# A change to a kernel

A Trainium2 kernel in raw Bass. Each change is traced through the code before it is run; then its result is given, and at the end why.

## The inputs

From the reference program:

~~~python
D_MODEL = 1024
BATCH = 1
SEQ = 512
DEPTH = 2
N_MIXERS = 2
HEAD_DIM = 128
N_MAIN_HEADS = 12
N_MEM_HEADS = 4
N_MEM = 256
INNER = (N_MAIN_HEADS + N_MEM_HEADS) * HEAD_DIM
MAIN_W = N_MAIN_HEADS * HEAD_DIM
MEM_W = N_MEM_HEADS * HEAD_DIM
RET_KEY_DIM = HEAD_DIM // 2
BLOCK_Q = 128
RET_CHUNK = 128
ROPE_BASE = 10000.0
EPS = 1e-6
NEG = -1e30
FOX_IN = 3 * MAIN_W + N_MAIN_HEADS + MEM_W + INNER
RET_IN = 2 * N_MAIN_HEADS * RET_KEY_DIM + MAIN_W + MEM_W + INNER
N_FOX = len(range(0, DEPTH, N_MIXERS))
N_RET = len(range(1, DEPTH, N_MIXERS))
DEPTH_2 = 1
CHUNK = 64
CONV_A_GROUPS = 8
CONV_A_GROUP_DIM = D_MODEL // 16
CONV_A_DIM = CONV_A_GROUPS * CONV_A_GROUP_DIM
CONV_A_WIDTH = 3
DN_HEADS = 4
DN_HEAD_DIM = D_MODEL // 8
DN_DIM = DN_HEADS * DN_HEAD_DIM
DN_CONV_WIDTH = 4
MIX_DIM = CONV_A_DIM + DN_DIM
IN_PROJ_DIM = 3 * CONV_A_DIM + 4 * DN_DIM + 2 * DN_HEADS
N_GROUPS = 4
EXPERTS_PER_GROUP = 8
N_EXPERTS = N_GROUPS * EXPERTS_PER_GROUP
TOP_K = 2
def setup_inputs(seed=0):
    out = dict(first_inputs(seed))
    for name, value in second_inputs(seed + 1).items():
        if name != "x":
            out[name + "_2"] = value
    return out
def setup_inputs(seed=0):
    import zlib
    import numpy as np
    out = dict(_drawn_inputs(seed))
    spreads = {}
    factors = {'mem_norm_g': 6.966}
    for name, (base, spread) in spreads.items():
        noise = np.random.default_rng([zlib.crc32(name.encode()), seed]).standard_normal(out[name].shape)
        drawn = base * np.exp(spread * noise) if base else spread * noise
        out[name] = __import__('jax').numpy.asarray(drawn.astype(out[name].dtype))
    for name, factor in factors.items():
        out[name] = (out[name] * factor).astype(out[name].dtype)
    return out
~~~

## The kernel

This version passes the check below. Parts that the changes do not touch are left out, as marked.

~~~python
import concourse.bass as bass
from concourse import mybir
from contextlib import ExitStack
F32 = mybir.dt.float32
F32R = mybir.dt.float32r
I32 = mybir.dt.int32
ALU = mybir.AluOpType
ACT = mybir.ActivationFunctionType
AX = mybir.AxisListType
P = 128
S = 512
D = 1024
NT = S // P
KD = D // P
# ... lines 15 to 17 left out
MAIN_W, MEM_W = NMAIN * HD, NMEM * HD
INNER = MAIN_W + MEM_W
NEG = -1e30
# ... lines 21 to 25 left out
C_END = C_LVL + NLVL * P
V_DNCONV, V_ACONV, V_ANORM, V_DNNORM, V_END = 0, 48, 60, 64, 65
N_F, N_BA, N_R, N_END = 0, 12, 20, 56
PANEL = 2048
RAW, SPLIT = 2, 3
NG, EPG = 4, 8
NE = NG * EPG
FF = 512
# ... lines 34 to 40 stand in the diff
def panel_order():
    order = []
    for e in range(NE + 1):
# ... lines 44 to 117 left out
def panel_weights(pn, g):
    L, kind = pn["layer"], pn["kind"]
    if kind == "o":
        r0 = MAIN_W + 256 * pn["g"] if pn["g"] < 2 else 256 * (pn["g"] - 2)
# ... lines 122 to 146 left out
def packed_panel(np, pn, g):
    rows = panel_weights(pn, g)
    return np.concatenate([np.concatenate(r, axis=1) if isinstance(r, list) else r for r in rows], axis=1)
def program(nc, A, out):
# ... lines 151 to 202 left out
    with ExitStack() as ctx:
        top = [16512]
        def at(name, shape, dt=F32, offset=None):
            size = 4
            for n in shape[1:]:
                size *= n
            if offset is None:
                offset = top[0]
                top[0] += (size + 31) // 32 * 32
            t = nc.alloc_sbuf_tensor_at(name, shape, dt, offset=offset)
            return t, offset
        cst, _ = at("cst", [P, C_END])
        x, _ = at("x", [P, NT, D])
        gbc, o_gbc = at("gbc", [P, D])
        rope, _ = at("rope", [P, 2, S], offset=o_gbc)
        wn_raw, _ = at("wn_raw", [P, KD, N_END])
        wn_hi, _ = at("wn_hi", [P, KD, N_END], F32R)
        wn_lo, _ = at("wn_lo", [P, KD, N_END], F32R)
        st_, _ = at("stats", [P, 256])
        w_hi, o_w = at("w_hi", [P, SPLIT, PANEL], F32R)
        w_lo, _ = at("w_lo", [P, SPLIT, PANEL], F32R)
        w_raw, _ = at("w_raw", [P, RAW, PANEL])
        hT_hi, o_hT = at("hT_hi", [P, KD, S], F32R)
        hT_lo, _ = at("hT_lo", [P, KD, S], F32R)
        aux, o_aux = at("aux", [P, 2, 2, S])
        gbx, _ = at("gbx", [P, D], offset=o_aux)
        junk, _ = at("junk", [P, D], offset=o_hT + 24576)
        qT, o_q = at("qT", [P, 2, 2, S])
        kT, _ = at("kT", [P, 2, 2, S])
        v, _ = at("v", [P, 2, NT, 256])
        mT_hi, _ = at("mT_hi", [P, KD, NM], F32R, offset=o_q)
        mT_lo, _ = at("mT_lo", [P, KD, NM], F32R, offset=o_q + 4 * KD * NM)
        zs, o_z = at("zs", [P, 2, 2, S])
        kvS, _ = at("kvS", [P, 2 * NMEM * NM], offset=o_z)
        oT_hi, _ = at("oT_hi", [P, 2, 2, S], F32R)
        oT_lo, _ = at("oT_lo", [P, 2, 2, S], F32R)
        kmT, _ = at("kmT", [P, NMEM, NM])
        vm, _ = at("vm", [P, 2, MEM_W])
        sc1, _ = at("sc1", [P, 4 * NM], offset=top[0] - 8192)
        sc1_b, _ = at("sc1_b", [P, NM], offset=top[0] - 4096)
        sc, o_s = at("sc", [P, 2, S])
        pT, _ = at("pT", [P, 2, S])
        og, _ = at("og", [P, S])
        tz, _ = at("tz", [P, S])
        assert top[0] + 2048 <= nc.sbuf_usable_end
        negc, _ = at("negc", [NMAIN, S], offset=top[0])
        xn, _ = at("xn", [P, 2, D], offset=o_s)
        sq, o_sq = at("sq", [P, S], offset=o_s + 4096)
        rt, _ = at("rt", [P, S], offset=top[0])
        gbr = aux[:].rearrange("p a b s -> p (a b) s")
        gq, _ = at("gq", [P, 4, S], offset=o_q)
        gk, _ = at("gk", [P, 4, S], offset=o_q + 8192)
        gv, _ = at("gv", [P, 4, S], offset=o_q + 16384)
        gz, _ = at("gz", [P, 4, S], offset=o_q + 24576)
        ya_hi, _ = at("ya_hi", [P, 4, S], F32R, offset=o_q + 32768)
        ya_lo, _ = at("ya_lo", [P, 4, S], F32R, offset=o_q + 40960)
        o_f = o_q + 49152
        hb, _ = at("hb", [P, 2, S], offset=o_f)
        sg, _ = at("sg", [P, 2, 520], offset=o_f + 4096)
        tz2, _ = at("tz2", [P, S], offset=o_f + 8256)
        sq2, _ = at("sq2", [P, 4, S], offset=o_f + 10304)
        gT, _ = at("gT", [4, S], offset=o_f)
        vn, _ = at("vn", [P, 4, S], offset=o_f)
        kg, _ = at("kg", [P, 4, S], offset=o_f + 8192)
        kd = gv
        dt_, _ = at("dt", [P, S], offset=o_f + 16384)
        dT, _ = at("dT", [P, S], offset=o_f + 18432)
        dt2, _ = at("dt2", [P, S], offset=o_hT + 16384)
        dT2, _ = at("dT2", [P, S], offset=o_hT + 18432)
        dts, dTs = (dt_, dt2), (dT, dT2)
        bt, _ = at("bt", [P, 2, S], offset=o_gbc)
        bt2, _ = at("bt2", [P, 2, S], offset=o_f + 16384)
# ... lines 275 to 280 stand in the diff
        U, _ = at("U", [P, 4, S], offset=o_hT + 16384)
        LT, _ = at("LT", [P, 4, S], offset=o_hT + 24576)
        nw, iT, ob = T_, LT, gk
        SS, _ = at("SS", [P, 2, S], offset=o_hT + 16384)
        vnw, _ = at("vnw", [P, 2, S], offset=o_hT + 16384 + 4096)
        yb_hi, _ = at("yb_hi", [P, 4, S], F32R, offset=o_hT)
        yb_lo, _ = at("yb_lo", [P, 4, S], F32R, offset=o_hT + 8192)
        vecs = st_[:, 140:140 + V_END]
# ... lines 289 to 297 stand in the diff
        mT, _ = at("mT", [P, 2, 256], offset=o_hT + 6144)
# ... lines 299 to 307 stand in the diff
        junk_r, _ = at("junk_r", [P, D], offset=o_s + 8192)
        def xn_t(n, t):
            return xn[:, t % 2, :] if t < 2 or n == 3 else xn_b[:, t - 2, :]
        def tile_bank(n, t, hf):
            return PB[(2 * t + hf) % 4 if n == 3 else 2 + hf]
# ... lines 313 to 322 stand in the diff
            fld[name] = rb[:, c0:c0 + NT * n].rearrange("p (t n) -> p t n", t=NT)
            c0 += NT * n
        def col(n):
            nonlocal c0
            c0 += n
            return rb[:, c0 - n:c0]
        gmx, gpm, m0, m1, gp, de, gsum = [col(4) for _ in range(7)]
        rk, ovk, ek, qk_, blk, tq = [col(8) for _ in range(6)]
        cnt, ovc, ovi, ove = [col(32) for _ in range(4)]
# ... lines 332 to 338 stand in the diff
        nea = gs[:, 192:196]
        ngn = gs[:, 196:212]
        logf = st_[:, 0:48]
# ... lines 342 to 351 left out
        PJ = [ctx.enter_context(nc.psum_tensor(f"PJ{i}", [P, D], F32)) for i in range(2)]
        PB = [ctx.enter_context(nc.psum_tensor(f"PB{i}", [P, S], F32)) for i in range(4)]
        PS, PT, PO = PB[0:2], PB[2], PB[3]
        def sem(name):
            return ctx.enter_context(nc.semaphore(name))
# ... lines 357 to 416 left out
                             "g_tup")]
        g_nmm, g_nw, g_imm, g_iT, g_eg, g_qd, g_vmm, g_vne, g_omm, g_oe, g_smm, g_se = [
            sem(n) for n in ("g_nmm", "g_nw", "g_imm", "g_iT", "g_eg", "g_qd", "g_vmm", "g_vne", "g_omm", "g_oe",
# ... lines 420 to 426 stand in the diff
        (r_mm, r_g, r_e, r_E, r_rk, r_dst, r_ov, r_tab, r_sc, r_ix, r_i2, r_set) = [
            sem(n) for n in ("r_mm", "r_g", "r_e", "r_E", "r_rk", "r_dst", "r_ov", "r_tab", "r_sc",
                             "r_ix", "r_i2", "r_set")]
# ... lines 430 to 438 stand in the diff
        v_ch = sem("v_ch")
        def ret_first(k):
            return k - 4 * units[k]["h"] - units[k]["i"]
# ... lines 442 to 456 left out
        def gain_wait(eng, n):
            eng.wait_ge(s_gain, 16 * n)
# ... lines 459 to 461 left out
        gains_before = [1, 1, 1, 2, 3, 3, 4, 5]
# ... lines 463 to 467 left out
        def _(sp):
            sp.dma_start(xn[:], A["mem"].rearrange("(t p) d -> p t d", p=P)).then_inc(s_mem, 16)
            sp.dma_start(cst[:], A["cst"]).then_inc(s_cst, 16)
            sp.dma_start(x[:], A["x"].rearrange("(t p) d -> p t d", p=P)).then_inc(s_x, 16)
            kv_back = [n for n, pn in enumerate(panels) if pn["layer"] == 1][0]
            for n, pn in enumerate(panels):
                if n == kv_back:
                    sp.wait_ge(v_done, 16)
                    sp.wait_ge(s_kv, 16)
# ... lines 477 to 480 left out
                if n == 1:
                    sp.dma_start(wn_raw[:], A["wn"].rearrange("(k p) n -> p k n", p=P)).then_inc(s_const, 16)
                    sp.dma_start(fb, A["rows"].broadcast_to([P, 20])).then_inc(s_const, 16)
                    sp.dma_start(vecs, A["vecs"]).then_inc(s_const, 16)
                    sp.dma_start(rowc, A["rowc"].broadcast_to([P, R_END])).then_inc(s_const, 16)
                if n >= RAW:
                    sp.wait_ge(hi_done, pieces[n - RAW])
                    sp.wait_ge(lo_done, pieces[n - RAW])
                sp.dma_start(w_raw[:, n % RAW, :], A["w_all"][n]).then_inc(raw_full[n % RAW], 16)
            def load_panel(e, j, n, full):
                one = slice(e, e + 1) if isinstance(e, int) else bass.ds(e, 1)
                sp.dma_start(m_slot(n), A["w_moe"][one, j].rearrange("o p n -> p (o n)")).then_inc(full, 16)
            sp.wait_ge(y_fin, 4)
            sp.wait_ge(mm_done, gdn_step)
            for n, (e, j) in enumerate(PANELS):
                if n == 5:
                    sp.wait_ge(mm_done, o2_first + 8)
                if n == 6:
# ... lines 499 to 504 stand in the diff
            sp.wait_ge(r_ov, 1)
            with sp.register("sp_nov") as r:
                sp.reg_load(r, ov[0:1, NOV:NOV + 1])
                with sp.If(sp.snap(r) > 0):
                    sp.wait_ge(m_mm, len(PANELS))
                    for b in range(NOV):
                        with sp.register(f"sp_e{b}") as re:
                            sp.reg_load(re, ov[0:1, b:b + 1])
                            e = nc.s_assert_within(sp.snap(re), 0, NE - 1)
                            for j in range(6):
                                if b:
                                    sp.wait_ge(m_mm, len(PANELS) + 2 * b - (j < 4))
                                load_panel(e, j, j, m_full[j])
            for t in range(NT):
                sp.wait_ge(s_x1, 5 + t)
                sp.dma_start(out[0, t * P:(t + 1) * P, :], x[:, t, :]).then_inc(s_out, 16)
            sp.wait_ge(s_out, 64)
# ... lines 522 to 526 left out
        def _(pool):
            pool.dma_start(gbc[:], A["gains"][2:3, :].broadcast_to([P, D])).then_inc(s_gain, 16)
            for L in range(2):
                if L == 1:
                    pool.wait_ge(s_read, 56)
                pool.dma_start(gbx[:], A["gains"][L:L + 1, :].broadcast_to([P, D])).then_inc(s_gx, 16)
# ... lines 533 to 536 left out
                else:
                    pool.wait_ge(n_xn, tiles_before[4])
                    pool.dma_start(rope[:], A["rope"].rearrange("a p s -> p a s")).then_inc(s_gain, 16)
# ... lines 540 to 548 left out
            pool.dma_start(gbc[:], A["gains"][6:7, :].broadcast_to([P, D])).then_inc(s_gain, 16)
            pool.wait_ge(s_read, NUNIT)
            pool.dma_start(gbx[:], A["gains"][3:4, :].broadcast_to([P, D])).then_inc(s_gx, 16)
# ... lines 552 to 568 left out
                                       LT[:, c, :].rearrange("p (h n) -> p h n", h=4), m, ALU.mult).then_inc(g_bt, 1)
                    n += 1
# ... lines 571 to 599 stand in the diff
                pool.indirect_dma_start(xs[0:rows, buf, :], None, A["scr_h"],
                                        bass.IndirectOffsetOnAxis(ap=at, axis=0),
                                        bounds_check=S - 1, oob_is_err=False).then_inc(done, 16)
            for p in range(NPAIR):
                if p >= 2:
                    pool.wait_ge(x_tr, p - 1)
                gather(P, p % 2, ix2[:, p:p + 1], x_g[p % 2])
            with pool.register("pool_nov") as r:
                pool.reg_load(r, ov[0:1, NOV:NOV + 1])
                with pool.If(pool.snap(r) > 0):
                    pool.wait_ge(x_tr, NPAIR)
# ... lines 611 to 625 stand in the diff
            def link(ins):
                ch[0] += 1
                ins.then_inc(a_ch, 1)
                act.wait_ge(a_ch, ch[0])
# ... lines 630 to 632 left out
            def split_hi(n, j):
# ... lines 634 to 639 left out
                act.activation(w_hi[:, n % SPLIT, j * w:(j + 1) * w], w_raw[:, n % RAW, j * w:(j + 1) * w],
                               ACT.Copy).then_inc(hi_done, 1)
# ... lines 642 to 661 left out
            def norm_hi(n):
                kind, nt = NORMS[n]
                dst = mT_hi if kind == "mem" else hT_hi
                for q in range(2 * nt):
                    t, hf = q // 2, q % 2
                    act.wait_ge(n_tr, 2 * tiles_before[n] + q + 1)
                    act.activation(dst[:, 4 * hf:4 * hf + 4, t * P:(t + 1) * P],
                                   PB[q % 4][:].rearrange("p (a b) -> p a b", a=4), ACT.Copy).then_inc(n_hi, 1)
            def narrow_out(n, w):
                act.wait_ge(nr_mm, n + 1)
                act.activation(nT[0:w, :], PB[1][0:w, :], ACT.Copy).then_inc(nr_sb, 1)
# ... lines 673 to 677 left out
            def forget_out():
                act.wait_ge(f_cum, 1)
                act.activation(negc[:], PB[1][0:NMAIN, :], ACT.Copy, scale=-1.0).then_inc(f_neg, 1)
            def slot(k, layer):
# ... lines 682 to 686 left out
                if in_layer(k - 1, layer) and units[k - 1]["kind"] != "ret":
# ... lines 688 to 691 left out
                    act.activation(pT[:, (k - 1) % 2, 0:un["w"]], PT[:, 0:un["w"]], ACT.Copy).then_inc(t_copied, 1)
# ... lines 693 to 704 left out
            def evacuate(s):
# ... lines 706 to 710 left out
                if kind in ("cq", "ck", "cv"):
# ... lines 712 to 716 left out
                    act.activation(sg[:, m % 2, 3:3 + S], pj[:, 0:S], ACT.Copy).then_inc(freed_act, 1)
                    return
                if kind == "ah":
                    if st["half"]:
                        act.wait_ge(q_fin, 9 + c)
                    act.activation(hb[:, c, :], pj[:, 0:S], ACT.Copy).then_inc(freed_act, 1)
# ... lines 723 to 810 left out
            def delta_net():
# ... lines 812 to 834 left out
                for c in range(4):
                    act.wait_ge(g_omm, c + 1)
                    act.activation(ob[:, :, c * P:(c + 1) * P], PB[1][:].rearrange("p (h n) -> p h n", h=4),
                                   ACT.Copy).then_inc(g_oe, 1)
# ... lines 839 to 847 left out
            def y_high(h):
                act.wait_ge(y_t, h + 1)
                act.activation(yb_hi[:, h, :], gz[:, h, :], ACT.Copy).then_inc(y_sd, 1)
# ... lines 851 to 864 left out
            def tile_squares(n, t):
# ... lines 866 to 869 left out
                act.activation(sd[:, t:t + 1], ss[:, t:t + 1], ACT.Sqrt, scale=1.0 / D, bias=epst).then_inc(n_sd, 1)
            def tile_hi(n, t):
                dst = hT_hi if n == 3 else rT_hi
                for hf in range(2):
                    act.wait_ge(n_tr, 2 * (tiles_before[n] + t) + hf + 1)
                    act.activation(dst[:, 4 * hf:4 * hf + 4, t * P:(t + 1) * P],
                                   tile_bank(n, t, hf)[:].rearrange("p (a b) -> p a b", a=4),
                                   ACT.Copy).then_inc(n_hi, 1)
# ... lines 878 to 884 left out
            for s, st in enumerate(steps):
                L = st["layer"]
                if s == 0 or steps[s - 1]["layer"] != L:
# ... lines 888 to 893 left out
                    if L == 0:
                        act.wait_ge(s_const, 64)
                        act.activation(wn_hi[:], wn_raw[:], ACT.Copy).then_inc(s_wn, 1)
# ... lines 897 to 927 left out
            def router_logits_out(t):
                ts = slice(t * P, (t + 1) * P)
                act.wait_ge(nr_mm, 3 + t)
                act.activation(nT[0:36, ts], (PB[1], PJ[0])[t % 2][0:36, ts], ACT.Copy).then_inc(nr_sb, 1)
# ... lines 932 to 934 left out
            act.activation(fld["ge"], fld["gs"], ACT.Exp).then_inc(r_e, 1)
            act.wait_ge(r_g, 2)
            act.activation(de, de, ACT.Exp).then_inc(r_e, 1)
            def x_copy_act(buf):
                return act.activation(xT[:, buf, 0:4, :].rearrange("p a b -> p (a b)"), PB[0][:], ACT.Copy)
            def tanh_half(i):
                return act.activation(th[:, i, :], PJ[0][:, S * i:S * i + 256], ACT.Tanh, scale=0.5)
# ... lines 942 to 953 stand in the diff
                if e:
                    act.wait_ge(h_tr, e)
                    mT_copy((e - 1) % 2).then_inc(h_cp, 1)
                if e < NE:
                    act.wait_ge(m_mm, PANEL_NO[e, 3] + 1)
                    if e >= 2:
                        act.wait_ge(h_mid, e - 1)
                    tanh_half(e % 2).then_inc(h_th, 1)
                if e % 2 == 0 and e // 2 + 1 < NPAIR:
                    p = e // 2 + 1
                    act.wait_ge(x_tr, p + 1)
                    x_copy_act(p % 2).then_inc(x_ca, 1)
# ... lines 966 to 975 stand in the diff
                    with act.Fori(0, NOV) as b:
                        act.wait_ge(x_tr, b + (NPAIR + 1))
                        x_copy_act(0).then_inc(x_ca, 1)
                        act.wait_ge(m_mm, b * 2 + (len(PANELS) + 1))
                        tanh_half(0).then_inc(h_th, 1)
# ... lines 981 to 992 stand in the diff
        @block.vector
        def _(dve):
            ch = [0]
            def link(ins):
                ch[0] += 1
                ins.then_inc(v_ch, 1)
                dve.wait_ge(v_ch, ch[0])
            def split_lo(n, j):
# ... lines 1001 to 1003 left out
                dve.tensor_tensor(w_lo[:, n % SPLIT, j * w:(j + 1) * w], w_raw[:, n % RAW, j * w:(j + 1) * w],
                                  w_hi[:, n % SPLIT, j * w:(j + 1) * w].bitcast(F32),
                                  ALU.subtract).then_inc(lo_done, 1)
            def norm_scale(n):
                kind, nt = NORMS[n]
                src = xn if kind == "mem" else x
                if n % 2 and kind == "x":
                    gain = gbx
                    dve.wait_ge(s_gx, 16 * gains_before[n])
                else:
                    gain = gbc
                    gain_wait(dve, gains_before[n])
# ... lines 1016 to 1027 left out
                for t in range(nt):
                    root(t)
                    if n == 6 and t >= 2:
                        dve.wait_ge(hn_st[t % 2], 16 * (t // 2))
# ... lines 1032 to 1040 left out
            def norm_lo(n, t):
                kind, nt = NORMS[n]
                hi, lo = (mT_hi, mT_lo) if kind == "mem" else (hT_hi, hT_lo)
                for hf in range(2):
                    q = 2 * t + hf
                    dve.wait_ge(n_hi, 2 * tiles_before[n] + q + 1)
                    dve.tensor_tensor(lo[:, 4 * hf:4 * hf + 4, t * P:(t + 1) * P],
                                      PB[q % 4][:].rearrange("p (a b) -> p a b", a=4),
                                      hi[:, 4 * hf:4 * hf + 4, t * P:(t + 1) * P].bitcast(F32),
                                      ALU.subtract).then_inc(n_lo, 1)
            def forget_in():
                dve.wait_ge(f_mm, 1)
                dve.tensor_tensor(logf.rearrange("p (t h) -> p t h", t=NT),
                                  PB[0][:, 0:48].rearrange("p (t h) -> p t h", t=NT),
                                  fb[:, 0:NMAIN].unsqueeze(1).broadcast_to([P, NT, NMAIN]),
                                  ALU.add).then_inc(f_in, 1)
            def forget_log():
                dve.wait_ge(f_ln, 1)
                dve.scalar_tensor_tensor(logf, logf, 0.0, absf, ALU.min, ALU.subtract).then_inc(f_log, 1)
# ... lines 1060 to 1082 left out
            def decay(k):
# ... lines 1084 to 1094 left out
            def gate(k):
                un = units[k]
                L, g, h = un["layer"], un["g"], un["h"]
                par = g % 2
# ... lines 1099 to 1106 left out
            def split_head(un):
                L, g, h = un["layer"], un["g"], un["h"]
                par = g % 2
# ... lines 1110 to 1312 left out
            def y_low(h):
                dve.wait_ge(y_sd, Y_HIGH[h])
                dve.tensor_tensor(yb_lo[:, h, :], gz[:, h, :], yb_hi[:, h, :].bitcast(F32),
                                  ALU.subtract).then_inc(y_fin, 1)
# ... lines 1317 to 1344 left out
            def tile_lo(n, t):
                hi, lo = (hT_hi, hT_lo) if n == 3 else (rT_hi, rT_lo)
                for hf in range(2):
                    dve.wait_ge(n_hi, 2 * (tiles_before[n] + t) + hf + 1)
                    dve.tensor_tensor(lo[:, 4 * hf:4 * hf + 4, t * P:(t + 1) * P],
                                      tile_bank(n, t, hf)[:].rearrange("p (a b) -> p a b", a=4),
                                      hi[:, 4 * hf:4 * hf + 4, t * P:(t + 1) * P].bitcast(F32),
                                      ALU.subtract).then_inc(n_lo, 1)
# ... lines 1353 to 1362 left out
            for s, st in enumerate(steps):
                L = st["layer"]
                if s == 0 or steps[s - 1]["layer"] != L:
# ... lines 1366 to 1370 left out
                    if L == 0:
                        dve.wait_ge(s_wn, 1)
                        dve.tensor_tensor(wn_lo[:], wn_raw[:], wn_hi[:].bitcast(F32), ALU.subtract).then_inc(s_wn, 1)
# ... lines 1374 to 1430 left out
            dve.tensor_tensor(F["gs"], Lg, wide(gmx, NG), ALU.subtract).then_inc(r_g, 1)
# ... lines 1432 to 1441 left out
            dve.tensor_tensor(de, m1, m0, ALU.subtract).then_inc(r_g, 1)
            for i in range(2):
                Ei = F[f"E{i}"]
                for g in range(NG):
                    tt(Ei[:, :, EPG * g:EPG * (g + 1)], F[f"oh{i}"],
                       F["goh"][:, :, g:g + 1].broadcast_to([P, NT, EPG]), ALU.mult)
# ... lines 1448 to 1453 stand in the diff
            tt(gates[:, 0:4], gp, gsum, ALU.mult)
            tt(gates[:, 4:8], gates[:, 0:4], de, ALU.mult)
            for i in range(2):
                tt(F["tm"], F[f"E{i}"], rowc[:, R_I32:R_I32 + NE].unsqueeze(1).broadcast_to([P, NT, NE]), ALU.mult)
# ... lines 1458 to 1474 left out
            tt(blk, ovk, qk_, ALU.add)
            link(dve.scalar_tensor_tensor(blk, blk, float(NE - 1), ek, ALU.add, ALU.subtract))
            link(dve.tensor_scalar(tq, qk_, 1.0, None, ALU.min))
# ... lines 1478 to 1486 stand in the diff
            link(dve.tensor_reduce(cx[:, 0:NOV], c7, AX.X, ALU.add))
            link(dve.tensor_scalar(cx[:, 0:NOV], cx[:, 0:NOV], float(NE - 1), None, ALU.min))
            link(dve.tensor_copy(cx[:, NOV:NOV + 1], ovi[:, NE - 1:NE]))
            dve.tensor_copy(ov[:], cx).then_inc(r_ov, 1)
            def x_copy_dve(buf):
                return dve.tensor_copy(xT[:, buf, 4:8, :].rearrange("p a b -> p (a b)"), PB[1][:])
# ... lines 1493 to 1547 stand in the diff
                kind, nt = NORMS[n]
                for q in range(2 * nt):
                    t, hf = q // 2, q % 2
# ... lines 1551 to 1576 left out
            def products(s, middle):
# ... lines 1578 to 1623 left out
                elif kind == "o":
                    wh, wl = w_view(n, 2)
                    par = st["g"] % 2
# ... lines 1627 to 1635 left out
            def scores(k):
                un = units[k]
                par, h, i, w, b = un["g"] % 2, un["h"], un["i"], un["w"], k % 2
# ... lines 1639 to 1676 left out
            def values(k):
                un = units[k]
                par, h, i, w = un["g"] % 2, un["h"], un["i"], un["w"]
# ... lines 1680 to 1920 left out
            def down_panel(j, n, i):
                w = m_slot(n)
                for kk in range(2):
                    for c in range(2):
                        last = pe.matmul(PJ[1][c * CAP:(c + 1) * CAP, S * i:S * i + S],
                                         mT[:, i, kk * P + j * CAP:kk * P + (j + 1) * CAP],
# ... lines 1927 to 1932 stand in the diff
                pe.wait_ge(x_g[p % 2], 16 * (p // 2 + 1))
# ... lines 1934 to 1939 stand in the diff
            for e in range(NE + 1):
                if e < NE:
                    if e % 2 == 0:
                        pe.wait_ge(x_ca, e // 2 + 1)
                        pe.wait_ge(x_cd, e // 2 + 1)
                    if e >= 2:
                        pe.wait_ge(h_mid, e - 1)
                for j in range(4):
                    if j == 2 and e:
                        pe.wait_ge(h_mid, e)
                        if e >= 3:
                            pe.wait_ge(h_cp, e - 2)
                        hidden_transpose((e - 1) % 2).then_inc(h_tr, 1)
                    if e < NE:
# ... lines 1954 to 1976 stand in the diff
                        pe.wait_ge(h_mid, b + NE)
                        for j in range(4):
                            pe.wait_ge(m_full[j], b * 16 + 16 * (SLOT_USES[j] + 1))
                            last = gate_up_panel(j, j, 0, 0, 0)
                        last.then_inc(m_mm, 1)
                        pe.wait_ge(h_mid, b + (NE + 1))
# ... lines 1983 to 1993 stand in the diff
    perm = np.zeros((P, P), f)
    for b in (0, 64):
# ... lines 1996 to 1998 left out
    parts = [np.eye(P), np.ones((P, P)), i <= j, i < j, np.where(j <= i, 0, NEG), np.where(i <= j, 0, NEG),
# ... lines 2000 to 2003 left out
    cst = np.concatenate([np.asarray(p, f) for p in parts], axis=1)
    inv = (1.0 / (f(10000.0) ** (np.arange(32, dtype=f) / f(32)))).astype(f)
    ang = (np.arange(S, dtype=f)[None, :] * inv[:, None]).astype(f)
    rope = np.stack([np.tile(np.cos(ang), (4, 1)), np.tile(np.sin(ang), (4, 1))]).astype(f)
    lg = np.log1p(-np.exp2(-5.0 - np.arange(NMAIN)))
    dist = np.arange(S)[None, None, :] - np.arange(P)[:, None, None]
    decay = np.where(dist >= 0, np.exp(lg[None, :, None] * np.maximum(dist, 0)), 0).astype(f)
    return cst, rope, decay
def kernel(**inputs):
# ... lines 2013 to 2021 left out
    cst, rope, decay = constants(np)
    arrays = {
# ... lines 2024 to 2029 left out
        "wn": np.concatenate([g["fox_w_in"][0][:, 3 * MAIN_W:3 * MAIN_W + NMAIN], g["w_in_2"][0][:, 3584:3592],
                              g["router_group_w_2"][0], g["router_expert_w_2"][0]], axis=1),
# ... lines 2032 to 2038 stand in the diff
    arrays = {k: np.ascontiguousarray(a) for k, a in arrays.items()}
    nc = bacc.Bacc("TRN2", target_bir_lowering=False, num_devices=1)
# ... lines 2041 to 2049 stand in the diff
    program(nc, A, out)
    r = run_bass_kernel_spmd(nc, [{"in_" + k: a for k, a in arrays.items()}], core_ids=[0])
    return r.results[0]["out_0"]
~~~

## The check

Each version is built for the chip and then run in the instruction-level simulator with its race detector on. The run must end, and the outputs must be finite and agree with the reference within bounds. A version can fail by a data race, a semaphore race, a deadlock, NaN or inf, wrong values, a read of memory that it has not written, or a refusal by the build. The simulator fills memory that was never written with NaN and refuses most reads of bytes that still belong to an earlier tile.

## Change 1, to the kernel above

~~~diff
--- before.py
+++ after.py
@@ -34,7 +34,7 @@
 CAP = 64
 NOV = (2 * S - 1) // CAP
 NB = NE + NOV + 1
-NSLOT = 14
+NSLOT = 17
 Y_ROOT, Y_HIGH = (1, 2, 4, 6), (3, 5, 7, 8)
 ROUND, HALF = float(3 << 22), (CAP - 1) / 2
 NPAIR = NE // 2
@@ -275,6 +275,7 @@
         def bt_(n):
             return (bt, bt2)[n % 4 // 2][:, n % 2, :]
         gs, _ = at("gs", [P, 512], offset=top[0])
+        toks, _ = at("toks", [P, S], offset=top[0])
         nT, _ = at("nT", [36, S], offset=top[0])
         T_, _ = at("T", [P, 4, S], offset=o_hT)
         TT, _ = at("TT", [P, 4, S], offset=o_hT + 8192)
@@ -289,9 +290,13 @@
         rowc = st_[:, 205:205 + R_END]
         m_a, _ = at("m_a", [P, 6, PANEL], offset=o_aux)
         m_b, _ = at("m_b", [P, 8, PANEL], offset=o_w)
+        m_c, _ = at("m_c", [P, 2, PANEL], offset=o_hT + 16384)
+        m_d, _ = at("m_d", [P, PANEL], offset=o_f)
         o_m = o_aux + 4 * 6 * PANEL
         xs, _ = at("xs", [P, 2, D], offset=o_m)
-        ys, _ = at("ys", [P, 2, S], offset=o_m + 8192)
+        yh, _ = at("yh", [P, 2, S], F32R, offset=o_s)
+        yl, _ = at("yl", [P, 2, S], F32R, offset=o_s + 4096)
+        G, _ = at("G", [P, 2, S], F32R, offset=o_s + 8192)
         th, _ = at("th", [P, 2, 256], offset=o_hT)
         sg_, _ = at("msl", [P, 2, 256], offset=o_hT + 2048)
         mid, _ = at("mid", [P, 2, 256], offset=o_hT + 4096)
@@ -299,9 +304,10 @@
         xT, _ = at("xT", [P, 2, KD, P], offset=o_hT + 8192)
         def m_slot(n):
             s = n % NSLOT
-            return m_a[:, s, :] if s < 6 else m_b[:, s - 6, :]
-        yg, _ = at("yg", [P, 2 * NT, D], offset=o_aux)
-        rb, _ = at("rb", [P, 2048], offset=o_hT + 18432)
+            if s < 14:
+                return m_a[:, s, :] if s < 6 else m_b[:, s - 6, :]
+            return m_c[:, s - 14, :] if s < 16 else m_d[:]
+        rb, _ = at("rb", [P, 2048], offset=o_hT)
         rT_hi, _ = at("rT_hi", [P, KD, S], F32R, offset=o_hT + 16384)
         rT_lo, _ = at("rT_lo", [P, KD, S], F32R, offset=o_w + 49152)
         xn_b, _ = at("xn_b", [P, 2, D], offset=o_f)
@@ -313,10 +319,16 @@
         oi = 16512 + 4 * C_END + 4 * NT * D + 4 * D
         ti, _ = at("ti", [P, NT], I32, offset=oi)
         di, _ = at("di", [P, 8], I32, offset=oi + 32)
-        yi, _ = at("yi", [P, 8], I32, offset=oi + 64)
-        ix, _ = at("ix", [P, NB], I32, offset=oi + 96)
-        ov, _ = at("ov", [P, NOV + 1], I32, offset=oi + 96 + 4 * NB)
-        ix2, _ = at("ix2", [P, NPAIR], I32, offset=oi + 96 + 4 * NB + 4 * (NOV + 1))
+        ix, _ = at("ix", [P, NB, 2], I32, offset=oi + 64)
+        ixb = ix[:].bitcast(F32)
+        ov, _ = at("ov", [P, NOV + 1], I32, offset=oi + 64 + 8 * NB)
+        ix2, _ = at("ix2", [P, NPAIR], I32, offset=oi + 64 + 8 * NB + 4 * (NOV + 1))
+        o_tg = oi + 64 + 8 * NB + 4 * (NOV + 1) + 4 * NPAIR
+        tg, _ = at("tg", [P, 8, 2], I32, offset=o_tg)
+        tgb = tg[:].bitcast(F32)
+        ixf, _ = at("ixf", [P, NB], offset=o_tg + 64)
+        hg, _ = at("hg", [P, NB], offset=o_tg + 64 + 4 * NB)
+        assert o_tg + 64 + 8 * NB <= oi + 4 * KD * N_END
         fld, c0 = {}, 0
         for name, n in (("L", 36), ("gs", 4), ("ge", 4), ("gw", 4), ("goh", 4), ("t4", 32), ("sel", 8), ("w8", 8),
                         ("oh0", 8), ("oh1", 8), ("E0", 32), ("E1", 32), ("E", 32), ("tm", 32)):
@@ -332,7 +344,7 @@
         cmp7 = col(NOV * NE)
         cx = col(NOV + 1)
         assert c0 <= 2048
-        gates = gs[:, 224:232]
+        gates = tgb[:, :, 1]
         ba = gs[:, 0:32].rearrange("p (c n) -> p c n", c=4)
         bexp, aexp, aabs = gs[:, 32:48], gs[:, 48:64], gs[:, 64:80]
         beta, lg, gn, egn, gl, edk, egl = [gs[:, 80 + 16 * n:96 + 16 * n] for n in range(7)]
@@ -420,7 +432,7 @@
                              "g_smm", "g_se")]
         y_sq, y_ms, y_sd, y_fin = [sem(n) for n in ("y_sq", "y_ms", "y_sd", "y_fin")]
         nr_mm, nr_sb = sem("nr_mm"), sem("nr_sb")
-        y_zero = sem("y_zero")
+        s_tok = sem("s_tok")
         y_t = sem("y_t")
         m_full = [sem(f"m_full{i}") for i in range(NSLOT)]
         hn_st = [sem("hn_st0"), sem("hn_st1")]
@@ -430,9 +442,7 @@
         m_mm, x_tr, x_ca, x_cd = [sem(n) for n in ("m_mm", "x_tr", "x_ca", "x_cd")]
         x_g = [sem("x_g0"), sem("x_g1")]
         h_th, h_sl, h_mid, h_tr, h_cp, y_ev = [sem(n) for n in ("h_th", "h_sl", "h_mid", "h_tr", "h_cp", "y_ev")]
-        y_st = [sem("y_st0"), sem("y_st1")]
-        c_g = [sem(f"c_g{i}") for i in range(2 * NT)]
-        c_x = sem("c_x")
+        y_lo, h_G, c_mm, c_add = [sem(n) for n in ("y_lo", "h_G", "c_mm", "c_add")]
         s_out = sem("s_out")
         s_x1 = sem("s_x1")
         a_ch = sem("a_ch")
@@ -499,6 +509,10 @@
                     sp.wait_ge(mm_done, NSTEP)
                 if n == 12:
                     sp.wait_ge(r_mm, 1)
+                    sp.dma_start(toks[:], A["toks"].broadcast_to([P, S])).then_inc(s_tok, 16)
+                if n == 16:
+                    for par in range(2):
+                        sp.wait_ge(hn_st[par], 16 * NT // 2)
                 if n >= NSLOT:
                     sp.wait_ge(m_mm, n - NSLOT + 1)
                 load_panel(e, j, n, m_full[n % NSLOT])
@@ -571,29 +585,26 @@
             pool.wait_ge(g_umm, 4 * NLVL)
             pool.dma_start(gbc[:], A["gains"][4:5, :].broadcast_to([P, D])).then_inc(s_gain, 16)
             pool.iota(ti[:], [[P, NT]], base=0, channel_multiplier=1).then_inc(r_set, 1)
-            pool.memset(ix[:], S).then_inc(r_set, 1)
-            pool.wait_ge(r_set, 2)
-            pool.dma_start(A["scr_tab"].rearrange("(p b) o -> p (b o)", p=CAP), ix[0:CAP, :]).then_inc(r_tab, 16)
+            pool.memset(ix[:, :, 0], S).then_inc(r_set, 1)
+            pool.memset(ix[:, :, 1], 0).then_inc(r_set, 1)
+            pool.wait_ge(r_set, 3)
+            pool.dma_start(A["scr_tab"].rearrange("(p b) o -> p b o", p=CAP), ix[0:CAP, :, :]).then_inc(r_tab, 16)
             for t in range(NT):
                 pool.wait_ge(n_xn, tiles_before[6] + t + 1)
                 pool.dma_start(A["scr_h"][t * P:(t + 1) * P, :], xn_t(6, t)).then_inc(hn_st[t % 2], 16)
             pool.memset(xs[:], 0.0).then_inc(r_set, 1)
-            pool.wait_ge(r_set, 3)
-            for r0 in range(NE * CAP, (NE + NOV) * CAP, P):
-                r1 = min(r0 + P, (NE + NOV) * CAP)
-                pool.dma_start(A["scr_y"][r0:r1, :], xs[0:r1 - r0, 0, :]).then_inc(y_zero, 16)
+            pool.wait_ge(r_set, 4)
             pool.dma_start(gbc[:], A["gains"][5:6, :].broadcast_to([P, D])).then_inc(s_gain, 16)
             pool.wait_ge(r_tab, 16)
             pool.wait_ge(r_dst, 1)
             for n in range(8):
                 pool.indirect_dma_start(A["scr_tab"], bass.IndirectOffsetOnAxis(ap=di[:, n:n + 1], axis=0),
-                                        ti[:, n % 4:n % 4 + 1], None).then_inc(r_sc, 16)
+                                        tg[:, n, :], None).then_inc(r_sc, 16)
             pool.wait_ge(r_sc, 128)
             for par in range(2):
-                pool.dma_start(ix[par * CAP:par * CAP + CAP, :],
-                               A["scr_tab"].rearrange("(p b) o -> p (b o)", p=CAP)).then_inc(r_ix, 16)
+                pool.dma_start(ix[par * CAP:par * CAP + CAP, :, :],
+                               A["scr_tab"].rearrange("(p b) o -> p b o", p=CAP)).then_inc(r_ix, 16)
             pool.wait_ge(r_i2, 2)
-            pool.wait_ge(y_zero, 16 * -(-NOV * CAP // P))
             pool.wait_ge(hn_st[0], 16 * NT // 2)
             pool.wait_ge(hn_st[1], 16 * NT // 2)
             def gather(rows, buf, at, done):
@@ -611,15 +622,7 @@
                     for b in range(NOV):
                         if b:
                             pool.wait_ge(x_tr, NPAIR + b)
-                        gather(CAP, 0, ix[0:CAP, NE + b:NE + b + 1], x_g[0])
-                    pool.wait_ge(y_st[0], 32 * (NPAIR + NOV))
-            for i in range(2):
-                pool.wait_ge(y_st[i], 32 * NPAIR)
-            for n in range(2 * NT):
-                i = n % 2 * NT + n // 2
-                pool.indirect_dma_start(yg[:, n, :], None, A["scr_y"],
-                                        bass.IndirectOffsetOnAxis(ap=yi[:, i:i + 1], axis=0),
-                                        bounds_check=(NE + NOV) * CAP - 1, oob_is_err=False).then_inc(c_g[n], 16)
+                        gather(CAP, 0, ix[0:CAP, NE + b, 0:1], x_g[0])
         @block.scalar
         def _(act):
             ch = [0]
@@ -942,12 +945,7 @@
             def mT_copy(i):
                 return act.activation(mT[:, i, :], PB[2 + i][:, 0:256], ACT.Copy)
             def y_copy(i):
-                return act.activation(ys[:, i, :], PJ[1][:, S * i:S * i + S], ACT.Copy)
-            def y_store(blk, i, done):
-                rows = slice(blk * CAP, blk * CAP + CAP) if isinstance(blk, int) else bass.ds(blk * CAP, CAP)
-                for h in range(2):
-                    act.dma_start(A["scr_y"][rows, h * S:(h + 1) * S],
-                                  ys[h * CAP:(h + 1) * CAP, i, :]).then_inc(done, 16)
+                return act.activation(yh[:, i, :], PJ[1][:, S * i:S * i + S], ACT.Copy)
             act.wait_ge(x_tr, 1)
             x_copy_act(0).then_inc(x_ca, 1)
             for e in range(NE + 1):
@@ -966,10 +964,8 @@
                 if e:
                     act.wait_ge(m_mm, PANEL_NO[e - 1, 5] + 1)
                     if e >= 3:
-                        act.wait_ge(y_st[(e - 1) % 2], 32 * ((e - 1) // 2))
+                        act.wait_ge(c_mm, 4 * ((e - 1) // 2))
                     y_copy((e - 1) % 2).then_inc(y_ev, 1)
-                    act.wait_ge(y_ev, e)
-                    y_store(e - 1, (e - 1) % 2, y_st[(e - 1) % 2])
             with act.register("act_nov") as r:
                 act.reg_load(r, ov[0:1, NOV:NOV + 1])
                 with act.If(act.snap(r) > 0):
@@ -981,12 +977,11 @@
                         act.wait_ge(h_tr, b + (NE + 1))
                         mT_copy(0).then_inc(h_cp, 1)
                         act.wait_ge(m_mm, b * 2 + (len(PANELS) + 2))
-                        act.wait_ge(y_st[0], b * 32 + 32 * NPAIR)
+                        act.wait_ge(c_mm, b * 4 + 4 * NPAIR)
                         y_copy(0).then_inc(y_ev, 1)
-                        act.wait_ge(y_ev, b + (NE + 1))
-                        y_store(b + NE, 0, y_st[0])
+                    act.wait_ge(c_add, 8 * (NPAIR + NOV))
             for t in range(NT):
-                act.wait_ge(c_x, 2 * t + 2)
+                act.wait_ge(c_add, 8 * (NPAIR - 1) + 2 * t + 2)
                 link(act.activation(PJ[t % 2][:], x[:, t, :], ACT.Square, accum_out=ss[:, t:t + 1]))
                 act.activation(sd[:, t:t + 1], ss[:, t:t + 1], ACT.Sqrt, scale=1.0 / D,
                                bias=epst).then_inc(n_sd, 1)
@@ -1448,6 +1443,9 @@
             dve.tensor_tensor(F["E"], F["E0"], F["E1"], ALU.add).then_inc(r_E, 1)
             red(gsum, F["ge"], ALU.add)
             link(dve.reciprocal(gp, gsum))
+            dve.wait_ge(r_set, 1)
+            for i in range(2):
+                link(dve.tensor_copy(tg[:, 4 * i:4 * i + 4, 0], ti[:]))
             dve.wait_ge(r_e, 2)
             link(dve.tensor_scalar(gsum, de, 1.0, None, ALU.add))
             link(dve.reciprocal(gsum, gsum))
@@ -1478,9 +1476,7 @@
             tt(blk, blk, tq, ALU.mult)
             tt(blk, blk, ek, ALU.add)
             link(dve.scalar_tensor_tensor(tq, rk, float(NB), blk, ALU.mult, ALU.add))
-            link(dve.tensor_copy(di[:], tq))
-            link(dve.scalar_tensor_tensor(tq, blk, float(CAP), rk, ALU.mult, ALU.add))
-            dve.tensor_copy(yi[:], tq).then_inc(r_dst, 1)
+            dve.tensor_copy(di[:], tq).then_inc(r_dst, 1)
             c7 = cmp7.rearrange("p (j e) -> p j e", j=NOV)
             tt(c7, ovi.unsqueeze(1).broadcast_to([P, NOV, NE]),
                rowc[:, R_J:R_J + NOV].unsqueeze(2).broadcast_to([P, NOV, NE]), ALU.is_le)
@@ -1493,55 +1489,85 @@
             def hidden_silu(i):
                 return dve.scalar_tensor_tensor(sg_[:, i, :], th[:, i, :], 1.0, PJ[0][:, S * i:S * i + 256],
                                                 ALU.add, ALU.mult)
-            def hidden_mid(i):
-                return dve.scalar_tensor_tensor(mid[:, i, :], sg_[:, i, :], 0.5, PJ[0][:, S * i + 256:S * i + S],
-                                                ALU.mult, ALU.mult)
+            def hidden_mid(i, b):
+                return dve.scalar_tensor_tensor(mid[:, i, :], sg_[:, i, :], hg[:, b:b + 1],
+                                                PJ[0][:, S * i + 256:S * i + S], ALU.mult, ALU.mult)
+            def slot_rows(i, b):
+                dve.tensor_scalar(G[:, i, :], toks[:], ixf[:, b:b + 1], None, ALU.is_equal).then_inc(h_G, 1)
+            def y_low(i):
+                dve.tensor_tensor(yl[:, i, :], PJ[1][:, S * i:S * i + S], yh[:, i, :].bitcast(F32),
+                                  ALU.subtract).then_inc(y_lo, 1)
+            def add_tile(n, t, banks):
+                dve.wait_ge(c_mm, 4 * n + t + 1)
+                if n:
+                    dve.wait_ge(c_add, 8 * n - 8 + 2 * t + 2)
+                for c in range(2):
+                    xc = x[:, t, c * S:(c + 1) * S]
+                    dve.tensor_tensor(xc, xc, banks[c][:], ALU.add).then_inc(c_add, 1)
+            def last_banks(t):
+                return PB[0:2] if t % 2 == 0 else PB[2:4]
             dve.wait_ge(r_ix, 32)
             for par in range(2):
                 rows = slice(par * CAP, par * CAP + CAP)
-                dve.tensor_copy(ix2[rows, :], ix[rows, par:NE:2]).then_inc(r_i2, 1)
+                dve.tensor_copy(ix2[rows, :], ix[rows, par:NE:2, 0]).then_inc(r_i2, 1)
+            link(dve.tensor_copy(ixf[:], ix[:, :, 0]))
+            link(dve.tensor_scalar(hg[:], ixb[:, :, 1], 0.5, None, ALU.mult))
+            dve.wait_ge(s_tok, 16)
+            slot_rows(0, 0)
+            slot_rows(1, 1)
             dve.wait_ge(x_tr, 1)
             x_copy_dve(0).then_inc(x_cd, 1)
-            for e in range(NE):
+            for e in range(NE + 1):
+                if e % 2 and e >= 3:
+                    p = (e - 3) // 2
+                    for t in range(NT):
+                        add_tile(p, t, PB[0:2])
+                    dve.wait_ge(c_mm, 4 * (p + 1))
+                    slot_rows(0, 2 * p + 2)
+                    slot_rows(1, 2 * p + 3)
+                if e == NE:
+                    dve.wait_ge(y_ev, NE)
+                    y_low((NE - 1) % 2)
+                    break
                 dve.wait_ge(h_th, e + 1)
                 hidden_silu(e % 2).then_inc(h_sl, 1)
                 dve.wait_ge(h_sl, e + 1)
                 if e >= 2:
                     dve.wait_ge(h_tr, e - 1)
-                hidden_mid(e % 2).then_inc(h_mid, 1)
+                hidden_mid(e % 2, e).then_inc(h_mid, 1)
                 if e % 2 == 0 and e // 2 + 1 < NPAIR:
                     p = e // 2 + 1
                     dve.wait_ge(x_tr, p + 1)
                     x_copy_dve(p % 2).then_inc(x_cd, 1)
+                if e:
+                    dve.wait_ge(y_ev, e)
+                    y_low((e - 1) % 2)
+            gain_wait(dve, gains_before[7])
+            for t in range(NT):
+                add_tile(NPAIR - 1, t, last_banks(t))
             with dve.register("dve_nov") as r:
                 dve.reg_load(r, ov[0:1, NOV:NOV + 1])
                 with dve.If(dve.snap(r) > 0):
-                    with dve.Fori(0, NOV) as b:
-                        dve.wait_ge(x_tr, b + (NPAIR + 1))
+                    for b in range(NOV):
+                        dve.wait_ge(x_tr, NPAIR + 1 + b)
                         x_copy_dve(0).then_inc(x_cd, 1)
-                        dve.wait_ge(h_th, b + (NE + 1))
+                        dve.wait_ge(c_mm, 4 * (NPAIR + b))
+                        slot_rows(0, NE + b)
+                        dve.wait_ge(h_th, NE + 1 + b)
                         hidden_silu(0).then_inc(h_sl, 1)
-                        dve.wait_ge(h_sl, b + (NE + 1))
-                        hidden_mid(0).then_inc(h_mid, 1)
-            def combine(t):
-                for n in (2 * t, 2 * t + 1):
-                    i = n % 2 * NT + t
-                    dve.wait_ge(c_g[n], 16)
-                    if n % 2:
-                        dve.wait_ge(c_x, n)
-                    dve.scalar_tensor_tensor(x[:, t, :], yg[:, n, :], gates[:, i:i + 1], x[:, t, :],
-                                             ALU.mult, ALU.add).then_inc(c_x, 1)
+                        dve.wait_ge(h_sl, NE + 1 + b)
+                        hidden_mid(0, NE + b).then_inc(h_mid, 1)
+                        dve.wait_ge(y_ev, NE + 1 + b)
+                        y_low(0)
+                        for t in range(NT):
+                            add_tile(NPAIR + b, t, PB[0:2])
             def last_norm(t):
                 dve.wait_ge(n_sd, sums_before[7] + t + 1)
                 link(dve.reciprocal(rstd[:, t:t + 1], sd[:, t:t + 1]))
                 dve.scalar_tensor_tensor(x[:, t, :], x[:, t, :], rstd[:, t:t + 1], gbc[:],
                                          ALU.mult, ALU.mult).then_inc(s_x1, 1)
-            gain_wait(dve, gains_before[7])
             for t in range(NT):
-                combine(t)
-                if t:
-                    last_norm(t - 1)
-            last_norm(NT - 1)
+                last_norm(t)
         @block.tensor
         def _(pe):
             def norm_transpose(n):
@@ -1927,6 +1953,28 @@
                                          w[:, kk * D + c * S:kk * D + (c + 1) * S],
                                          start=(j == 0 and kk == 0), stop=(j == 1 and kk == 1))
                 return last
+            def combine(n, t, banks, experts):
+                parts = [(i, y) for i in experts for y in (yh, yl)]
+                for m, (i, y) in enumerate(parts):
+                    for c in range(2):
+                        rows = slice(c * CAP, (c + 1) * CAP)
+                        last = pe.matmul(banks[c][:], G[rows, i, t * P:(t + 1) * P], y[rows, i, :],
+                                         start=(m == 0), stop=(m == len(parts) - 1))
+                last.then_inc(c_mm, 1)
+            def pair_combine(p, t):
+                if t == 0:
+                    pe.wait_ge(y_lo, 2 * p + 2)
+                    pe.wait_ge(h_G, 2 * p + 2)
+                if p == NPAIR - 1:
+                    pe.wait_ge(c_add, 8 * p + 2 * max(t - 1, 0))
+                    combine(p, t, PB[0:2] if t % 2 == 0 else PB[2:4], (0, 1))
+                    return
+                if t == 0:
+                    pe.wait_ge(x_ca, min(p + 3, NPAIR))
+                    pe.wait_ge(x_cd, min(p + 3, NPAIR))
+                else:
+                    pe.wait_ge(c_add, 8 * p + 2 * t)
+                combine(p, t, PB[0:2], (0, 1))
             def panel_ready(n):
                 pe.wait_ge(m_full[n % NSLOT], 16 * (n // NSLOT + 1))
             def transpose_next(p):
@@ -1934,6 +1982,8 @@
                 if p:
                     pe.wait_ge(x_ca, p)
                     pe.wait_ge(x_cd, p)
+                if p >= 3:
+                    pe.wait_ge(c_add, 8 * (p - 2))
                 pair_transpose(p % 2).then_inc(x_tr, 1)
             pe.wait_ge(r_dst, 1)
             transpose_next(0)
@@ -1954,23 +2004,27 @@
                         n = PANEL_NO[e, j]
                         panel_ready(n)
                         gate_up_panel(j, n, e % 2, e // 2 % 2, e % 2).then_inc(m_mm, 1)
+                    if e % 2 and e >= 3:
+                        pair_combine((e - 3) // 2, j)
                 if e % 2 == 0 and e // 2 + 1 < NPAIR:
                     transpose_next(e // 2 + 1)
                 if e:
                     pe.wait_ge(h_cp, e)
                     if e >= 3:
                         pe.wait_ge(y_ev, e - 2)
+                        pe.wait_ge(y_lo, e - 2)
                     for j in range(2):
                         n = PANEL_NO[e - 1, 4 + j]
                         panel_ready(n)
                         down_panel(j, n, (e - 1) % 2).then_inc(m_mm, 1)
+            for t in range(NT):
+                pair_combine(NPAIR - 1, t)
             with pe.register("pe_nov") as r:
                 pe.reg_load(r, ov[0:1, NOV:NOV + 1])
                 with pe.If(pe.snap(r) > 0):
                     with pe.Fori(0, NOV) as b:
                         pe.wait_ge(x_g[0], b * 16 + (8 * NPAIR + 16))
-                        pe.wait_ge(x_ca, b + NPAIR)
-                        pe.wait_ge(x_cd, b + NPAIR)
+                        pe.wait_ge(c_add, b * 8 + 8 * NPAIR)
                         pair_transpose(0).then_inc(x_tr, 1)
                         pe.wait_ge(x_ca, b + (NPAIR + 1))
                         pe.wait_ge(x_cd, b + (NPAIR + 1))
@@ -1983,11 +2037,16 @@
                         pe.wait_ge(h_cp, b + NE)
                         hidden_transpose(0).then_inc(h_tr, 1)
                         pe.wait_ge(h_cp, b + (NE + 1))
-                        pe.wait_ge(y_ev, b + NE)
+                        pe.wait_ge(y_lo, b + NE)
                         for j in range(2):
                             pe.wait_ge(m_full[4 + j], b * 16 + 16 * (SLOT_USES[4 + j] + 1))
                             last = down_panel(j, 4 + j, 0)
                         last.then_inc(m_mm, 1)
+                        pe.wait_ge(y_lo, b + (NE + 1))
+                        pe.wait_ge(h_G, b + (NE + 1))
+                        for t in range(NT):
+                            pe.wait_ge(c_add, b * 8 + (8 * NPAIR + 2 * t))
+                            combine(NPAIR, t, PB[0:2], (0,))
 def constants(np):
     f = np.float32
     i, j = np.arange(P)[:, None], np.arange(P)[None, :]
@@ -2032,7 +2091,7 @@
         "rows": np.concatenate([g["fox_b_f"], g["dn_a_log_2"], g["dn_dt_bias_2"]], axis=1),
         "vecs": np.concatenate([vec("dn_conv_w_2", 12), vec("conv_a_w_2", 4), vec("conv_a_norm_g_2", 4),
                                 vec("dn_norm_g_2", 1)], axis=1),
-        "cst": cst, "rope": rope, "decay": decay,
+        "cst": cst, "rope": rope, "decay": decay, "toks": np.arange(S, dtype=np.float32)[None],
         "rowc": np.concatenate([np.arange(NG, 0, -1), np.arange(EPG, 0, -1), np.arange(NE),
                                 ]).astype(np.float32)[None],
     }
@@ -2041,9 +2100,8 @@
     A = {k: nc.dram_tensor("in_" + k, a.shape, mybir.dt.from_np(a.dtype), kind="ExternalInput").ap()
          for k, a in arrays.items()}
     out = nc.dram_tensor("out_0", (1, S, D), F32, kind="ExternalOutput").ap()
-    A["scr_tab"] = nc.dram_tensor("scr_tab", (CAP * NB, 1), I32).ap()
+    A["scr_tab"] = nc.dram_tensor("scr_tab", (CAP * NB, 2), I32).ap()
     A["scr_h"] = nc.dram_tensor("scr_h", (S, D), F32).ap()
-    A["scr_y"] = nc.dram_tensor("scr_y", ((NE + NOV) * CAP, D), F32).ap()
     A["scr_g"] = nc.dram_tensor("scr_g", (4, S), F32).ap()
     A["scr_kv"] = nc.dram_tensor("scr_kv", (P, 2 * NMEM * NM), F32).ap()
     A["scr_c"] = nc.dram_tensor("scr_c", (NMAIN, S), F32).ap()
~~~

### Trace

1. The hunks in diff order.
   - NSLOT goes from 14 to 17.
   - `toks` sits at top[0], over `gs`, `nT` and `rt`.
   - `m_c` is at o_hT+16384 and `m_d` at o_f. `ys` goes. `yh`, `yl` and `G` are at o_s, +4096 and +8192.
   - `rb` moves to o_hT.
   - `ix` gains a second column. `tg`, `ixf` and `hg` are new, and `gates` becomes a view of `tg`.
   - Semaphores y_zero, y_st, c_g and c_x go. s_tok, y_lo, h_G, c_mm and c_add come.
   - SP loads toks and waits on hn_st at n=16.
   - Pool writes and scatters pairs, and the final gathers go.
   - ACT writes `yh`. DVE writes `G`, `yl` and `hg`, and adds into x. PE combines through PB.
   - The host adds toks and widens scr_tab.

2. Layout. The six 8192-byte tensors qT to oT_lo end at o_q+49152 = o_f, where kmT starts. kmT and vm take 8192, so o_s = o_f+8192. `m_d` fills o_f..o_s exactly. `xs` at o_aux+49152 ends at o_aux+57344 = o_f. `G` ends at o_s+12288 = top[0], and `toks` takes the 2048 bytes that the assert reserves. `m_c` takes o_hT+16384..32768. xT ends at o_hT+16384, and m_b's 65536 bytes end at o_hT. No two live buffers share bytes here.

3. The index area has 4·8·56 = 1792 bytes. NOV = 1023//64 = 15 and NB = 48. ix is at 64..448, ov to 512, ix2 to 576, tg to 640, ixf to 832 and hg to 1024. It fits.

4. Do loads 12 to 16 overwrite something live? `sp.wait_ge(r_mm, 1)` precedes toks and panels 12 onward. It already guards rT_lo under slot 12. The logits in nT leave under nr_mm and nr_sb, so r_mm looks like the later transpose of nT; its increment is in omitted lines. The only printed later user of gs, `gates`, has moved out. Panel 16 lands on xn_b, whose stores (t=2 and 3) are covered by waits of 32 on both hn_st. Each counts two stores, so 32 is the full total.

5. `rb` now lies under th, msl, mid and mT. ACT's first th write follows m_mm for panel (0,3). PE needs x_cd 1 for that panel, and DVE issues x_copy_dve(0) after its last use of rb, the copy to ov. The Trainium skill's PSUM page states that the VectorE queue is strict FIFO. That closes the overlap.

6. Table. Is tg written before the scatter? Column 0 is copied from ti after r_set 1, which is iota, the first Pool increment. Column 1 comes from the two gate products. Both precede di's r_dst, which Pool waits for. Entry n holds tile n%4 and choice n//4, the order di uses. Row rk·48+blk of two words agrees with `(p b) o -> p b o`. Empty slots hold (512, 0): toks ends at 511, so G is zero there, and hg is zero. The gather leaves old xs rows for index 512, and xs was zeroed, so the values stay finite. Both 64-partition halves of ix are loaded, so ixf and hg are valid on 128 partitions.

7. Arithmetic. hg carries 0.5·gate and replaces 0.5 in hidden_mid, so y is weighted before the down product. down_panel puts column half c on partitions 64c..64c+63. combine uses G[rows, i] as [64,128] and y[rows, i] as [64,512] into banks[c], so token rows and column half match. yh and yl are the usual float32r split. G is exactly 0 or 1.

8. PE row tiles: c=0 writes only banks[0] and c=1 only banks[1], so different row tiles never meet in one bank during a combine. start is set at m=0 in each bank and the other three parts accumulate. Each DVE operation has at most one PSUM tensor input.

9. First pair, e=3. PE issues gate/up panel 0, then pair_combine(0,0), which waits y_lo 2, h_G 2, x_ca 3 and x_cd 3. DVE gives y_lo 2 at its e=2, and pair 2 was transposed at PE e=2 and copied at ACT and DVE e=2. So nothing waits in a circle. t=1 waits c_add 2, t=2 waits 4 and t=3 waits 6, which DVE supplies in its e=3 block. hidden_transpose at j=2 needs h_mid 3, given before that block. ACT e=3 waits c_mm 4 before rewriting yh[0], and PE delivers it before its down product.

10. Middle, e=5: c_mm 8 guards yh[0] for expert 4, as pair 1 is combined at PE e=5. PE's down for expert 4 waits y_ev 3 and y_lo 3, the readers of expert 2's bank. transpose_next(3) at e=4 waits c_add 8. slot_rows waits c_mm 4(p+1) before rewriting G. add_tile waits for the previous pair's additions to the same x tile.

11. End of the pipeline: could combine(14,0) at e=31 overwrite PB before pair 13's last additions? The last transpose, p=15 at e=28, waited only c_add 104. At e=31 x_ca is clamped to 16 and c_add 112 is not waited for. But h_G must be 30, and DVE issues those slot_rows at its e=29 after the additions of pair 13. y_lo 30 is later still. By strict FIFO the h_G increment follows the additions, so the bank is free, though by a less direct edge.

12. Pair 15: y_lo 32 comes from DVE's e=32 exit, h_G 32 from e=31. t=0 waits c_add 120, t=1 waits 120, t=2 waits 122 and t=3 waits 124. Banks alternate PB[0:2] and PB[2:4]; h_cp 32 has freed PB[2:4]. DVE reads the same alternation. c_mm ends at 64 and c_add at 128.

13. Overflow branch, b=0: x_g[0] 144, c_add 128, x_ca and x_cd 17. DVE waits c_mm 64, writes G and gives h_G 33, then h_mid 33. ACT waits c_mm 64, y_ev is 33 and y_lo 33. The combine waits start at 128. At b=14 the total is c_add 248 = 8·31, ACT's last wait. SLOT_USES is computed in lines left out.

14. Final norm: without overflow ACT waits 122, 124, 126 and 128, so each tile has both halves added. PJ's last DVE readers precede those additions. last_norm waits n_sd, which follows ACT's read. xn under yh is safe because every gather waits both hn_st totals.

15. Weighing: no certain fault appears. The riskiest new access is the write to PB[0:2] by combine(14,0), closed by `pe.wait_ge(h_G, 2 * p + 2)` together with VectorE's FIFO. The remaining doubt is in r_mm's omitted increment and any omitted user of gs. The forecast is that the version runs to the end with right values.

Verdict before the run: it passes the check (chance of passing: 77 in 100).

### Result

The version passed the check. It also gave the right result on a Trainium2 chip.

## Why change 1 passed

A near version read memory that it had not written, or went out of bounds:

~~~text
RuntimeError: Attempt to read data for sbuf tensor tg_140 (id: 97) accessed memory that's potentially conflicting with
  - tgb_141 (line 212, 
~~~

From that version to this one:

~~~diff
--- before.py
+++ after.py
@@ -321,10 +321,10 @@
         di, _ = at("di", [P, 8], I32, offset=oi + 32)
         ix, _ = at("ix", [P, NB, 2], I32, offset=oi + 64)
-        ixb, _ = at("ixb", [P, NB, 2], offset=oi + 64)
+        ixb = ix[:].bitcast(F32)
         ov, _ = at("ov", [P, NOV + 1], I32, offset=oi + 64 + 8 * NB)
         ix2, _ = at("ix2", [P, NPAIR], I32, offset=oi + 64 + 8 * NB + 4 * (NOV + 1))
         o_tg = oi + 64 + 8 * NB + 4 * (NOV + 1) + 4 * NPAIR
         tg, _ = at("tg", [P, 8, 2], I32, offset=o_tg)
-        tgb, _ = at("tgb", [P, 8, 2], offset=o_tg)
+        tgb = tg[:].bitcast(F32)
         ixf, _ = at("ixf", [P, NB], offset=o_tg + 64)
         hg, _ = at("hg", [P, NB], offset=o_tg + 64 + 4 * NB)
~~~

The pass holds most narrowly where `tg` carries two kinds of word. DVE writes the token numbers through `tg` and the gates through `gates = tgb[:, :, 1]`, and Pool's scatter then reads both words with `tg[:, n, :]`. `pool.wait_ge(r_dst, 1)` orders that read after the writes, because `di`'s increment comes later on the same DVE queue.

`tgb = tg[:].bitcast(F32)` keeps the gate writes inside the tensor that is read. The near version allocated `tgb` as a second tensor at `o_tg`. Its message refuses a read of `tg` as "potentially conflicting with" `tgb`, so the gate column belonged to the other name. The reading instruction is not printed; it is likely the scatter. `ixb` had the same fault in reverse (loaded as `ix`, read as `ixb`), but the message does not name it.

The rule, that the simulator refuses most reads through one allocation of bytes written under another, comes from the message and the stated check. Address and bits are the same in both forms, so the near version would likely run the same on the chip; not run.

The combine is also ordered. For pair 14, `h_G` 30 comes after pair 13's additions on DVE, whose queue the skill's PSUM page calls strict FIFO.

The trace in hindsight. The forecast was right. Step 11 closes the hardest ordering: the last transpose waited only for `c_add` 104, and `h_G` 30 covers the missing 112. The recounts of steps 2, 3 and 9 to 14 agree. Step 6 followed who writes and reads `tg` but never asked under which tensor's name the gate words are written, the one point where the near version broke; step 1 only noted that `gates` "becomes a view of `tg`". Step 4 rested on the left-out increment of `r_mm`, step 13 on the left-out `SLOT_USES`. The pass supports the first; whether the overflow branch ran is not shown.

To carry over. When a change packs integers and floats into one table, check that each word is read through the tensor under which it was written, by a bitcast view and not by a second allocation at the same offset.
